# A change to a kernel

A Trainium2 kernel in raw Bass. Each change is traced through the code before it is run; then its result is given, and at the end why.

## The inputs

From the reference program:

~~~python
D_MODEL = 1024
BATCH = 1
SEQ = 256
DEPTH = 2
H_A = 8
DH_A = 128
D_CQ = 256
ROT_A = DH_A // 4
H_IDX = 8
D_IDX = 64
ROT_IDX = D_IDX // 4
TOPK_MAX = 256
Q_BLOCK = 128
ROPE_THETA = 500000.0
MAX_POS_OFFSET = 1024
N_R = 64
H_R = D_MODEL // N_R
D_R = H_R * N_R
LORA_W = 64
LORA_A = 64
LORA_V = 32
LORA_G = 128
GN_EPS = 64e-5
D_FF = ((8 * D_MODEL // 3 + 127) // 128) * 128
CONV_W = 3
LN_EPS = 1e-5
ATT_SIZES = (D_CQ, DH_A, DH_A, D_IDX, H_IDX)
RWKV_SIZES = (D_R, D_R, D_R, LORA_W, LORA_A, LORA_G)
N_ATT = sum(ATT_SIZES)
N_GATE = 2 * D_MODEL
N_RWKV = sum(RWKV_SIZES)
N_IN0 = N_ATT + N_GATE + N_RWKV
N_IN = N_IN0 + LORA_V
kernel_name = 'hybrid_dsa_rwkv7_deepnorm_trunk'
~~~

The reference program's inputs, by name, type and shape:

~~~text
x: float32 [1, 256, 1024]
positions: int32 [1, 256]
w_in0: float32 [1024, 5960]
w_in_rest: float32 [1, 1024, 5992]
b_gate: float32 [2, 2048]
g_cq: float32 [2, 256]
w_uq: float32 [2, 256, 1024]
w_iq: float32 [2, 256, 512]
g_ik: float32 [2, 64]
b_ik: float32 [2, 64]
w_oa: float32 [2, 1024, 1024]
mu_rwkv: float32 [2, 3328]
mu_vres: float32 [1, 32]
w0: float32 [2, 1024]
w2: float32 [2, 64, 1024]
a0: float32 [2, 1024]
a2: float32 [2, 64, 1024]
v0: float32 [1, 1024]
v2: float32 [1, 32, 1024]
g2: float32 [2, 128, 1024]
k_k: float32 [2, 1024]
k_a: float32 [2, 1024]
r_k: float32 [2, 16, 64]
g_lnx: float32 [2, 1024]
b_lnx: float32 [2, 1024]
w_ob: float32 [2, 1024, 1024]
w_out: float32 [2, 1024, 1024]
ln1_g: float32 [2, 1024]
ln1_b: float32 [2, 1024]
w_up: float32 [2, 1024, 5632]
conv_w: float32 [2, 3, 2816]
conv_b: float32 [2, 2816]
w_down: float32 [2, 2816, 1024]
ln2_g: float32 [2, 1024]
ln2_b: float32 [2, 1024]
~~~

## The kernel

This version passes the check below. Parts that the changes do not touch are left out, as marked.

~~~python
import math
from contextlib import ExitStack
import numpy as np
import concourse.bass as bass
from concourse import mybir
F32 = mybir.dt.float32
F32R = mybir.dt.float32r
I32 = mybir.dt.int32
U32 = mybir.dt.uint32
ALU = mybir.AluOpType
ACT = mybir.ActivationFunctionType
AX = mybir.AxisListType.X
P = 128
D = 1024
T = 256
DEPTH = 2
TT = T // P
KB = D // P
# ... lines 19 to 37 left out
GROUPS = 4
GB = KB // GROUPS
# ... lines 40 to 43 left out
GATES_FIRST = 3
GATES_CHUNKS = [1,1,1,2]
LEVEL_GAPS = [[5, 6, 7, 9, 10, 12]] + [[0, 1, 5, 6, 9, 10]] * (GROUPS - 1)
# ... lines 47 to 58 stand in the diff
    return [("rkv", 3 * (g + 1) + t) for t in RKV_ORDER] + gates_of(g)
def gates_of(g):
    start = GATES_FIRST + sum(GATES_CHUNKS[:g])
    return [("gate", i) for i in range(start, start + GATES_CHUNKS[g])]
def pairs_done(g, lev=None, c=None):
    ends = [(p, gap_of(g, 4 * i + 3)) for i, p in enumerate(round_pairs(g))]
# ... lines 65 to 69 left out
def stream_order(layer):
    s = [("att", i) for i in range(5)]
    s += [("lora", 0), ("lora", 1)] + ([("vres", 0)] if layer else [])
# ... lines 73 to 78 left out
    s += [("oa", i) for i in range(KB)] + [("ob", i) for i in range(KB)] + [("out", i) for i in range(KB)]
# ... lines 80 to 83 left out
def rkv_slots(g):
    return [("rkv", 8 * t + GB * g + b) for t in (RKV_ORDER if g else range(3)) for b in range(GB)]
SLOTS = [(l, *s) for l in range(DEPTH) for s in stream_order(l)]
SLOT_AT = {s: n for n, s in enumerate(SLOTS)}
SPLIT = ("oa", "ob", "out", "up", "down")
SPLITS = [s for s in SLOTS if s[1] in SPLIT and not (s[1] == "oa" and s[2] < 2 * OA_EARLY)]
# ... lines 90 to 96 stand in the diff
CPAR = [("b_gate", 16), ("mu", 27), ("w0", 8), ("a0", 8), ("v0", 8), ("k_k", 8), ("k_a", 8), ("r_k", 8),
        ("g_lnx", 8), ("b_lnx", 8), ("g_cq", 2), ("conv_w", 3 * FB), ("conv_b", FB)]
CPAR_AT = {n: sum(w for _, w in CPAR[:i]) for i, (n, _) in enumerate(CPAR)}
# ... lines 100 to 116 left out
    def inc(self, r, name):
        self.next += 1
        assert self.value[r, name] == self.next, (r, name, self.value[r, name], self.next)
        return self.sem, 1
def trunk(nc, x_in, pos_in, stream, lora_in, cpar_in, rpar_in, const_in, masks_in, out, x_dram, v_dram):
    ctx = ExitStack()
    with ctx:
        def sb(name, shape, dt=F32):
            return ctx.enter_context(nc.sbuf_tensor(name, shape, dt))
        rounded = {}
        def sb_or_parts(name, shape):
            with nc.sbuf_tensor(f"{name}_r", shape, F32R) as t:
                pass
            rounded[name] = t
# ... lines 131 to 150 left out
        xT = sb_or_parts("xT", [P, KB, T])
        gates = sb_or_parts("gates", [P, 2 * KB, T])
        yb = sb_or_parts("yb", [P, KB, T])
        oT = sb_or_parts("oT", [P, H_A, T])
        qT = oT
        mid_hi = [sb(f"mid_hi{i}", [P, D], F32R) for i in range(NM)]
        vf = sb("vf", [P, GB, T])
        lora_w = sb("lora_w", [P, 3, D])
        lora = sb("lora", [P, 3, T])
# ... lines 160 to 202 left out
        for name in ("o_hi0", "o_hi1", "yb_hi0", "yb_hi1", "w_hi2", "w_lo2"):
            rounded[name] = sb(name, [P, 4, T], F32R)
        sq = sb("sq", [P, NU, CH])
        akV = sq
        Zs, Qs, S = sb("Zs", [P, GB, CH]), sb("Qs", [P, GB, CH]), sb("S", [P, 2, GB, CH])
# ... lines 208 to 217 left out
        def words(name):
            t = rounded[name]
# ... lines 220 to 222 left out
        def f32(parts):
            return parts.bitcast(F32)
        w_hi = [words(t) for t in ("tha_kkn", "b_k", "w_hi2", "arc0")]
        w_lo = [words(t) for t in ("rs_ks", "vs_dC", "w_lo2", "X_Y")]
        o_hi = [words(t) for t in ("o_hi0", "o_hi1")]
        yb_hi = [words(t) for t in ("yb_hi0", "yb_hi1")]
        mix_hi = [rounded["gates"][:, KB + i, :] for i in range(KB)]
# ... lines 230 to 236 stand in the diff
            return t[i // 4][:, T * (i % 4):T * (i % 4) + T]
        def blocks(t, i, n):
            return t[:, i:i + n, :].rearrange("p a b -> p (a b)")
        YB_RUNS = [[(0, 4), (4, 2)], [(6, 2)]]
        def yb_hi_run(i, n):
            return yb_hi[i // 4][:, T * (i % 4):T * (i % 4 + n)]
        conv = [dA, dB]
        def flat(t):
            return t[:, :, :].rearrange("p a b -> p (a b)")
# ... lines 246 to 270 left out
        x_saved = sem("x_saved")
# ... lines 272 to 280 left out
        def pair_slots(n):
            kind, i = n
            return {"lora": [("lora", 0), ("lora", 1)], "vres": [("vres", 0)],
                    "rkv": [("rkv", 8 * (i % 3) + GB * (i // 3) + b) for b in range(GB)],
                    "gate": [("gate", 2 * i), ("gate", 2 * i + 1)],
                    "oa": [("oa", 2 * i), ("oa", 2 * i + 1)], "ob": [("ob", 2 * i), ("ob", 2 * i + 1)],
                    "up": [("up", i), ("up", FB + i)]}[kind]
        pairs = []
        for l in L2:
            seen = []
            for s in stream_order(l):
                kind, i = s
                n = {"lora": ("lora", 0), "vres": ("vres", 0), "rkv": ("rkv", i % 8 // 2 * 3 + i // 8),
                     "gate": ("gate", i // 2), "oa": ("oa", i // 2), "ob": ("ob", i // 2),
# ... lines 295 to 301 left out
        shifted = ("lora", "vres", "rkv")
        act_dense = Steps(sem("act_dense"), [sum([[n] if n[0] in shifted + ("gate",) else
                                                  [n, (n, "tanh"), (n, "hi")] if n[0] == "up" else []
                                                  for k, n in pairs if k == l], []) for l in L2])
        dve_dense = Steps(sem("dve_dense"), [sum([[n] if n[0] in shifted + ("oa", "ob") else
                                                  [(n, "conv1"), (n, "conv"), (n, "silu"), (n, "whole"), n] if n[0] == "up" else []
                                                  for k, n in pairs if k == l], []) for l in L2])
        def pair_free(l, n):
            return act_dense(l, n) if n[0] == "gate" else dve_dense(l, (n, "whole") if n[0] == "up" else n)
# ... lines 311 to 315 left out
        KB_O = KB - 2 * OA_EARLY
# ... lines 317 to 319 left out
        act_parts = by_layer("act_parts", ["xr"] + parts)
        dve_parts = by_layer("dve_parts", ["xr"] + parts + [f"x{i}" for i in range(4)])
# ... lines 322 to 324 left out
        def mids_by(gap):
            return sum(n <= gap for n in mid_last) + NM
        pe_x = by_layer("pe_x", [f"T{i}" for i in range(4)] + [f"A{k}" for k in range(3)]
                        + [f"U{i}" for i in range(4)] + [f"B{k}" for k in range(3)])
        act_x = by_layer("act_x", [f"T{i}" for i in range(4)] + ["Aax"] + [f"U{i}" for i in range(4)] + ["Bax"])
# ... lines 330 to 334 left out
        act_lora = by_layer("act_lora", ["tanh"])
# ... lines 336 to 379 left out
        def _(sp):
# ... lines 381 to 387 left out
            sp.dma_start(flat(cpar), cpar_in).then_inc(inputs_in, 16)
# ... lines 389 to 393 left out
            def save_x():
                sp.wait_ge(*dve_x(0, "Bn1b"))
                sp.dma_start(x_dram.rearrange("(a p) d -> p a d", p=P), x_tok[:, :, :]).then_inc(x_saved, 16)
            def load_x(l):
                sp.wait_ge(*used(l, "gate", 2 * KB - 1))
                if l:
                    sp.wait_ge(x_saved, 16)
                sp.dma_start(x_tok[:, :, :], (x_dram if l else x_in).rearrange("(a p) d -> p a d", p=P)
                             ).then_inc(x_back, 16)
            between = {SLOT_AT[l, "gate", 2 * KB - 1] + RING: (lambda l=l: load_x(l)) for l in L2}
# ... lines 404 to 429 left out
        def _(pool):
            def small_rows(l):
# ... lines 432 to 435 left out
                pool.dma_start(flat(lora_w), lora_in[l]).then_inc(lora_landed, 16)
# ... lines 437 to 488 left out
        def _(pe):
# ... lines 490 to 493 left out
            def pair_pieces(l, n, rhs):
                d = pair_at[l, n]
                dst = tok(d % 2)
                def piece(b, name, k0):
                    if b == 0 and k0 == 0 and d >= 2:
                        pe.wait_ge(*pair_free(*pairs[d - 2]))
                    if (l, *name) in MID_AT:
                        m = MID_AT[l, *name] % MID_PER_LAYER
                        pe.wait_ge(*dve_mid(l, m))
                        hi, lo = mid_hi[m % NM], rounded["ring"][:, SLOT_AT[l, *name] % RING, :]
                        if n[0] == "oa":
# ... lines 505 to 511 stand in the diff
                        for kb in range(k0, k0 + 4):
                            mm = pe.matmul(dst[:, b, :], w[:, kb * P:kb * P + P], rhs[:, kb, :],
                                           start=(kb == 0), stop=(kb == KB - 1))
# ... lines 515 to 518 left out
            def o_parts(kb):
                return block_of(o_hi, kb), rounded["oT"][:, kb, :]
# ... lines 521 to 527 left out
            def product(dst, left, right, start, stop):
                (lh, ll), (rh, rl) = left, right
# ... lines 530 to 532 left out
            def split_blocks(l, n, rhs):
                d = pair_at[l, n]
                def block(b, name):
# ... lines 536 to 538 left out
                    for kb in range(KB):
                        parts = rhs(kb)
                        if n == ("up", 0) and b == 0 and kb % 2 == 0:
                            pe.wait_ge(*dve_parts(l, f"x{kb // 2}"))
                        mm = product(tok(d % 2)[:, b, :], [x[:, kb * P:kb * P + P] for x in w], parts,
                                     kb == 0, kb == KB - 1)
# ... lines 545 to 559 left out
            def prep_1(r):
                l, g = divmod(r, GROUPS)
                if g == 0:
                    pe.wait_ge(*act_lora(l, "tanh"))
# ... lines 564 to 567 left out
                for b in range(GB):
                    c = (GB * g + b) * P
                    zw = pe.matmul(tok(6)[:, b, :], lora_w[0:64, 0, c:c + P], lora[0:64, 0, :], start=True, stop=True)
                    if b == GB - 1:
                        zw.then_inc(*pe_prep.inc(r, "zw"))
                    za = pe.matmul(tok(7)[:, b, :], lora_w[64:128, 0, c:c + P], lora[64:128, 0, :], start=True, stop=True)
                za.then_inc(*pe_prep.inc(r, "za"))
            def prep_v(r):
                l, g = divmod(r, GROUPS)
                if l:
                    pe.wait_ge(*dve_par(l, "lsig"))
                    pe.wait_ge(*act_prep(r, "thw"))
                    for b in range(GB):
                        c = (GB * g + b) * P
                        mm = pe.matmul(tok(6)[:, b, :], lora_w[:, 2, c:c + P], lora[:, 2, :], start=True, stop=True)
# ... lines 583 to 614 left out
            def bonus(r):
# ... lines 616 to 618 left out
                pe.matmul(bank(6), C["bones"], flat(tmp), start=True, stop=True).then_inc(*pe_bonus.inc(r, "bonus"))
# ... lines 620 to 666 left out
            def wkv(r, fill):
# ... lines 668 to 688 left out
                pe.wait_ge(*(dve_prep(r, "v") if l else dve_dense(l, ("rkv", 3 * g + 2))))
# ... lines 690 to 787 left out
            for l in L2:
                transposed_x(l, "T")
                for c in range(5):
                    w = slot(l, "att", c)
                    n = min(P, N_ATT - c * P)
                    for t in range(TT):
                        dst = bank(2 + t)[:, c * P:c * P + n] if c < 4 else bank(4)[:, t * P:t * P + n]
                        for kb in range(KB):
                            if c == 0 and t == 0 and kb % 2 == 0:
                                pe.wait_ge(*act_x(l, f"T{kb // 2}"))
# ... lines 798 to 886 left out
                oa = [b for i in range(OA_EARLY, 4) for b in split_blocks(l, ("oa", i), o_parts)]
# ... lines 888 to 891 left out
                def yb_parts(kb):
                    if kb in (0, 6):
                        pe.wait_ge(*dve_parts(l, f"yb{kb // 6}"))
# ... lines 895 to 920 left out
                token_major("out", KB, lambda i: (mix_hi[i], mix_lo[i]),
                            lambda i: pe.wait_ge(*dve_parts(l, f"mix{i // 2}")), "A")
# ... lines 923 to 926 left out
                token_major("down", FB, lambda i: (hid_hi[i], hid_lo[i]),
                            lambda i: pe.wait_ge(*dve_dense(l, ("up", i))), "B")
        @block.scalar
        def _(act):
# ... lines 931 to 936 left out
            def mids_up_to(l, end):
                for m in range(act_mid.next - l * MID_PER_LAYER, min(end, MID_PER_LAYER)):
                    k = l * MID_PER_LAYER + m
                    n = SLOT_AT[MIDS[k]]
                    act.wait_ge(landed[n % RING], 16 * (n // RING + 1))
                    if m >= NM:
                        act.wait_ge(*used(*MIDS[k - NM]))
                    act.copy(mid_hi[m % NM][:, :], ring[:, n % RING, :]).then_inc(*act_mid.inc(l, m))
            def rkv(l, g, t):
                r = GROUPS * l + g
                if t == RKV_ORDER[0] and g:
                    act.wait_ge(*dve_prep(r - 1, "rkk"))
                if t == 2 and g:
                    act.wait_ge(*dve_bv(r - 1, "bv"))
                    if l == 0:
                        act.wait_ge(v_saved, 16 * g)
                dst = [rs[:, :, :], ks[:, :, :], vs_own][t]
                shift_scaled(l, ("rkv", 3 * g + t), dst, [8 * t + GB * g + b for b in range(GB)])
            def gate(l, i):
                act.wait_ge(*pair_done(l, ("gate", i)))
                src = tok(pair_at[l, ("gate", i)] % 2)
                for b in range(2):
                    last = act.activation(gates[:, 2 * i + b, :], src[:, b, :], ACT.Tanh, scale=0.5,
                                          bias=dp("hgate", 2 * i + b))
                last.then_inc(*act_dense.inc(l, ("gate", i)))
            def xT_out(l, w):
                for i in range(4):
                    act.wait_ge(*pe_x(l, f"{w}{i}"))
                    dst = xT if w == "T" else xT_hi
                    act.copy(dst[:, 2 * i:2 * i + 2, :], tok(X_BANKS[w][i])).then_inc(*act_x.inc(l, f"{w}{i}"))
            def split_hi(l, m):
# ... lines 968 to 972 left out
                act.copy(w_hi[m % NS], ring[:, n % RING, :]).then_inc(*act_split.inc(l, m))
# ... lines 974 to 976 left out
            def prep_kk(r):
                l, g = divmod(r, GROUPS)
                act.wait_ge(*dve_dense(l, ("rkv", 3 * g + 1)))
                if r:
                    act.wait_ge(*pe_bonus(r - 1, "bonus"))
                for b in range(GB):
                    last = act.activation(tmp[:, b, :], ks[:, b, :], ACT.Square, scale=cp(l, "k_k", GB * g + b))
                last.then_inc(*act_prep.inc(r, "kk2"))
            def prep_tanh(r, what, bias, dst, src):
                g = r % GROUPS
                act.wait_ge(*pe_prep(r, {"thw": "zw", "tha": "za", "thv": "zv"}[what]))
                for b in range(GB):
                    last = act.activation(dst[:, b, :], tok(src)[:, b, :], ACT.Tanh, scale=0.5, bias=dp(bias, GB * g + b))
                last.then_inc(*act_prep.inc(r, what))
            def prep_exp(r):
                g = r % GROUPS
                act.wait_ge(*dve_prep(r, "cp"))
                act.activation(flat(dA), flat(dB), ACT.Exp, scale=-DECAY).then_inc(*act_prep.inc(r, "P"))
                act.activation(flat(dC), flat(dC), ACT.Exp, scale=-DECAY).then_inc(*act_prep.inc(r, "Pp"))
                act.activation(flat(dB), flat(dB), ACT.Exp, scale=DECAY).then_inc(*act_prep.inc(r, "iP"))
                act.wait_ge(*pe_prep(r, "ss"))
                act.wait_ge(*act_prep(r, "tha"))
                for b in range(GB):
                    last = act.activation(tmp[:, b, :], tha[:, b, :], ACT.Identity, scale=dp("hka", GB * g + b),
# ... lines 1001 to 1005 left out
            def y_norm(r):
                l, g = divmod(r, GROUPS)
                act.wait_ge(*pe_yT(r, "yT"))
                for b in range(GB):
                    u = slice(NCH * b, NCH * b + NCH)
                    last = act.activation(yt[:, u, :], unit64(6)[:, u, :], ACT.Identity,
                                          scale=cp(l, "g_lnx", GB * g + b), bias=cp(l, "b_lnx", GB * g + b))
# ... lines 1013 to 1020 left out
            def att_pT(l, g):
                act.wait_ge(*pe_att(l, f"pT{g}"))
                act.copy(pT, ps[:, 6:8, 0:384]).then_inc(*act_att.inc(l, f"pT{g}"))
            def att_o(l, g):
                act.wait_ge(*pe_att(l, f"o{g}"))
                act.copy(oT[:, 2 * g:2 * g + 2, :], tok(6)).then_inc(*act_att.inc(l, f"o{g}"))
            def levels(r, lev):
                for k in range(2):
                    act.wait_ge(*pe_wkv(r, f"W{lev}{k}"))
                    act.copy(W[:, 4 * k:4 * k + 4, :], half64("W", k)).then_inc(*act_wkv.inc(r, f"W{lev}{k}"))
                    mids_up_to(r // GROUPS, mids_by(GAPS * (r % GROUPS) + 1 + 2 * lev + k))
                if lev == 1:
                    act.wait_ge(*pe_wkv(r, "tokK"))
                    act.copy(kt, unit64(5)).then_inc(*act_wkv.inc(r, "tokK"))
# ... lines 1035 to 1039 left out
                    act.copy(akV[:, :, :], unit64(4)).then_inc(*act_wkv.inc(r, "akV"))
                if lev == 2:
# ... lines 1042 to 1044 left out
                    act.copy(ktV[:, :, :], unit64(4)[:, 0:(NCH - 1) * GB, :]).then_inc(*act_wkv.inc(r, "ktV"))
            def chunk(r, c):
                act.wait_ge(*pe_wkv(r, f"Q{c}"))
                act.copy(Qs[:, :, :], step64(3)).then_inc(*act_wkv.inc(r, f"Q{c}"))
            for l in L2:
                r0 = GROUPS * l
                if l:
                    act.wait_ge(v_saved, 16 * GROUPS)
                    act.dma_start(flat(vf), v_dram[0]).then_inc(v_back, 16)
                xT_out(l, "T")
                if l == 0:
# ... lines 1056 to 1061 stand in the diff
                act.copy(p_tok[:, :, 512:N_ATT], bank(4)[:, 0:T].rearrange("p (t n) -> p t n", t=TT)[:, :, 0:N_ATT - 512]
                         ).then_inc(*act_att.inc(l, "p"))
                act.wait_ge(*act_att(l, "p"))
                for t in range(TT):
# ... lines 1066 to 1078 stand in the diff
                    last = act.activation(cqT[:, kb, :], tok(6)[:, kb, :], ACT.Identity, scale=cp(l, "g_cq", kb))
                last.then_inc(*act_att.inc(l, "cqT"))
                act.wait_ge(*pe_att(l, "kT"))
                act.wait_ge(zeroed, 2)
# ... lines 1083 to 1098 stand in the diff
                    last = act.copy(qiT[:, 2 * i:2 * i + 2, :], tok(2 + i))
                last.then_inc(*act_att.inc(l, "qiT"))
                act.wait_ge(*pe_att(l, "qT"))
                for i in range(4):
                    last = act.copy(qT[:, 2 * i:2 * i + 2, :], tok(4 + i))
# ... lines 1104 to 1112 left out
                prep_exp(r0)
                gate(l, 0)
                if l:
# ... lines 1116 to 1124 stand in the diff
                    if r:
                        act.wait_ge(*pe_wkv(r - 1, f"y{NCH - 1}"))
                    act.copy(Y, stack.unsqueeze(1).broadcast_to([P, NU, CH])).then_inc(*act_wkv.inc(r, "resetY"))
                    act.wait_ge(*(dve_prep(r, "v") if l else dve_dense(l, ("rkv", 3 * g + 2))))
                    if l == 0:
                        act.dma_start(v_dram[g], flat(vs_own)).then_inc(v_saved, 16)
                    elif nxt:
                        act.dma_start(flat(vf), v_dram[g + 1]).then_inc(v_back, 16)
                    mids_up_to(l, mids_by(GAPS * g - 1))
                    act.wait_ge(*pe_wkv(r, "V"))
                    act.copy(Vc, unit64(6)).then_inc(*act_wkv.inc(r, "Vc"))
                    act.wait_ge(*pe_wkv(r, "tokB"))
                    act.copy(bt, unit64(7)).then_inc(*act_wkv.inc(r, "tokB"))
                    mids_up_to(l, mids_by(GAPS * g + 1))
                    mids_up_to(l, mids_by(GAPS * g + 3))
                    for lev in range(LEVELS):
# ... lines 1141 to 1144 left out
                        if lev == 3:
# ... lines 1146 to 1148 left out
                            act.copy(gT[:, :, :], tok(7)).then_inc(*act_g.inc(r, "g"))
                            act.wait_ge(*pe_wkv(r, "rkV"))
                            act.copy(yt[:, :, :], unit64(5)).then_inc(*act_wkv.inc(r, "rkV"))
                        for kind, i in pairs_done(g, lev=lev - 1):
                            if kind == "rkv":
                                rkv(l, g + 1, i % 3)
# ... lines 1155 to 1160 left out
                        if not nxt and lev == 4:
                            act.copy(o_hi[0], blocks(oT, 0, 4)).then_inc(*act_parts.inc(l, "o0"))
                    att_o(l, g)
                    if not nxt:
                        act.wait_ge(*act_att(l, f"o{g}"))
                        act.copy(o_hi[1], blocks(oT, 4, 4)).then_inc(*act_parts.inc(l, "o1"))
# ... lines 1167 to 1169 left out
                    for c in range(NCH):
                        mids_up_to(l, mids_by(GAPS * g + 13 + 3 * c))
                        for kind, i in pairs_done(g, c=c - 1):
                            if kind == "gate":
                                gate(l, i)
                            elif kind == "rkv":
                                rkv(l, g + 1, i % 3)
# ... lines 1177 to 1179 left out
                        if c in (1, 2):
                            mids_up_to(l, mids_by(GAPS * g + 15 + 3 * c))
# ... lines 1182 to 1188 left out
                def yb_high(j):
                    act.wait_ge(*dve_y(r0 + GROUPS - 2 + j, "yb"))
                    for i, n in YB_RUNS[j]:
                        last = act.copy(yb_hi_run(i, n), blocks(yb, i, n))
                    last.then_inc(*act_parts.inc(l, f"yb{j}"))
# ... lines 1194 to 1200 left out
                for i in range(4):
                    splits_up_to(l, KB_O + 2 * i + 2 + NS)
                    act.wait_ge(*dve_x(l, f"mix{i}"))
                    act.copy(rounded["gates"][:, KB + 2 * i:KB + 2 * i + 2, :], gates[:, 2 * i:2 * i + 2, :]
                             ).then_inc(*act_parts.inc(l, f"mix{i}"))
                act.wait_ge(x_back, 16 * (l + 1))
                act.mul(flat(x_tok), flat(x_tok), ALPHA).then_inc(*act_x.inc(l, "Aax"))
                splits_up_to(l, KB_O + 2 * KB + NS)
                xT_out(l, "U")
                act.mul(flat(x_tok), flat(x_tok), ALPHA).then_inc(*act_x.inc(l, "Bax"))
                for i in range(FB):
                    n = ("up", i)
                    act.wait_ge(*pair_done(l, n))
                    if i >= 2:
                        act.wait_ge(*dve_dense(l, ("up", i - 2)))
                    c, th = conv[i % 2][:, 0, :], conv[i % 2][:, 1, :]
                    act.activation(c, tok(pair_at[l, n] % 2)[:, 0, :], ACT.Identity, scale=cp(l, "conv_w", 2 * FB + i),
                                   bias=cp(l, "conv_b", i)).then_inc(*act_dense.inc(l, n))
                    splits_up_to(l, KB_O + 2 * KB + 2 * i + 1 + NS)
                    act.wait_ge(*dve_dense(l, (n, "conv")))
                    act.activation(th, c, ACT.Tanh, scale=0.5).then_inc(*act_dense.inc(l, (n, "tanh")))
                    splits_up_to(l, KB_O + 2 * KB + 2 * i + 2 + NS)
                    act.wait_ge(*dve_dense(l, (n, "whole")))
                    act.copy(hid_hi[i], th).then_inc(*act_dense.inc(l, (n, "hi")))
                splits_up_to(l, per_layer)
        @block.vector
        def _(dve):
            def shift_add(l, n, dst, blocks):
                dve.wait_ge(*act_dense(l, n))
                src = tok(pair_at[l, n] % 2)
                for b, m in enumerate(blocks):
                    last = dve.scalar_tensor_tensor(out=dst[:, b, 1:T], in0=src[:, b, 0:T - 1], scalar=cp(l, "mu", m),
                                                    in1=dst[:, b, 1:T], op0=ALU.mult, op1=ALU.add)
                last.then_inc(*dve_dense.inc(l, n))
            def mids_up_to(l, end):
                for m in range(dve_mid.next - l * MID_PER_LAYER, min(end, MID_PER_LAYER)):
                    k = SLOT_AT[MIDS[l * MID_PER_LAYER + m]] % RING
                    dve.wait_ge(*act_mid(l, m))
                    dve.tensor_tensor(rounded["ring"][:, k, :], ring[:, k, :], f32(mid_hi[m % NM][:, :]), ALU.subtract
                                      ).then_inc(*dve_mid.inc(l, m))
            def rkv(l, g, t):
                dst = [rs[:, :, :], ks[:, :, :], vs_own][t]
                shift_add(l, ("rkv", 3 * g + t), dst, [8 * t + GB * g + b for b in range(GB)])
            def rotate(l, name, x1, x2, f0, nf, heads, out1=None, out2=None):
# ... lines 1245 to 1255 left out
                dve.tensor_tensor(o1, t[0], t[1], ALU.subtract)
                return dve.tensor_tensor(o2, t[2], t[3], ALU.add)
            def prep_decay(r):
# ... lines 1259 to 1261 left out
                dve.tensor_scalar(flat(dA), flat(dA), 0.5, 0.5, ALU.mult, ALU.add).then_inc(*dve_prep.inc(r, "s"))
                dve.wait_ge(*dve_prep(r, "s"))
                dve.tensor_tensor_scan(flat(dB), C["scan"], flat(dA), 0.0, ALU.mult, ALU.add).then_inc(*dve_prep.inc(r, "cum"))
                dve.wait_ge(*dve_prep(r, "cum"))
                dve.tensor_tensor(flat(dC), flat(dB), flat(dA), ALU.subtract).then_inc(*dve_prep.inc(r, "cp"))
# ... lines 1267 to 1275 left out
            def prep_v(r):
                if r >= GROUPS:
                    g = r % GROUPS
                    dve.wait_ge(*act_prep(r, "thv"))
                    dve.wait_ge(*dve_dense(r // GROUPS, ("rkv", 3 * g + 2)))
# ... lines 1281 to 1283 left out
                    dve.tensor_tensor(y_bd_free(r), flat(vf), flat(vs_own), ALU.subtract
                                      ).then_inc(*dve_prep.inc(r, "v1"))
                    dve.wait_ge(*dve_prep(r, "v1"))
                    dve.scalar_tensor_tensor(out=y_bd_free(r), in0=flat(thv), scalar=1.0, in1=y_bd_free(r), op0=ALU.add,
                                             op1=ALU.mult).then_inc(*dve_prep.inc(r, "v2"))
                    dve.wait_ge(*dve_prep(r, "v2"))
                    dve.scalar_tensor_tensor(out=flat(vs_own), in0=y_bd_free(r), scalar=0.5, in1=flat(vs_own), op0=ALU.mult,
# ... lines 1291 to 1295 left out
            def prep_keys(r):
# ... lines 1297 to 1304 left out
                dve.tensor_tensor(flat(ks), flat(ks), flat(tmp), ALU.mult).then_inc(*dve_prep.inc(r, "k2"))
                dve.scalar_tensor_tensor(out=flat(tha), in0=flat(tha), scalar=1.0, in1=flat(kkn), op0=ALU.add, op1=ALU.mult
# ... lines 1307 to 1313 left out
            def prep_bk(r):
                dve.wait_ge(*act_prep(r, "iP"))
                dve.wait_ge(*dve_prep(r, "kb"))
                dve.scalar_tensor_tensor(out=flat2(b_of), in0=flat(tha), scalar=-0.5, in1=flat(dB), op0=ALU.mult, op1=ALU.mult
                                         ).then_inc(*dve_prep.inc(r, "bneg"))
                dve.tensor_tensor(flat2(k_of), flat(ks), flat(dB), ALU.mult).then_inc(*dve_prep.inc(r, "kp"))
# ... lines 1320 to 1337 left out
            def grams(r):
# ... lines 1339 to 1342 left out
                turned(r, "X0", X, Y)
                masked(r, "nTrb", nT_rb, 2)
                if r % GROUPS:
# ... lines 1346 to 1355 stand in the diff
                    if lev < LEVELS - 1:
                        dve.wait_ge(*pe_wkv(r, f"XW{lev}{k}"))
                        update(r, X, f"X{lev}{k}", 1, lev, k)
# ... lines 1359 to 1363 left out
                    mids_up_to(r // GROUPS, mids_by(GAPS * (r % GROUPS) + 1 + 2 * lev + k))
# ... lines 1365 to 1401 left out
            def y_out(r):
                g = r % GROUPS
                dve.wait_ge(*act_y(r, "yn"))
                dve.tensor_tensor(flat(yt), flat(yt), flat(bv), ALU.add).then_inc(*dve_y.inc(r, "yb1"))
                dve.wait_ge(*dve_y(r, "yb1"))
                dve.tensor_tensor(flat2(yb[:, GB * g:GB * g + GB, :]), flat(yt), flat(gT), ALU.mult
                                  ).then_inc(*dve_y.inc(r, "yb"))
            def bonus(r):
                dve.wait_ge(*pe_bonus(r, "bonus"))
                dve.tensor_tensor(flat(bv), bank(6), flat(vs_own), ALU.mult).then_inc(*dve_bv.inc(r, "bv"))
# ... lines 1412 to 1434 left out
            def splits_up_to(l, end):
                for m in range(dve_split.next - l * per_layer, min(end, per_layer)):
# ... lines 1437 to 1441 left out
                    dve.tensor_tensor(w_lo[m % NS], ring[:, n % RING, :], f32(w_hi[m % NS]), ALU.subtract
                                      ).then_inc(*dve_split.inc(l, m))
            def mix_rest(l, i):
                dve.wait_ge(*act_parts(l, f"mix{i}"))
                parts = rounded["gates"]
                dve.tensor_tensor(parts[:, 2 * i:2 * i + 2, :], gates[:, 2 * i:2 * i + 2, :],
                                  f32(parts[:, KB + 2 * i:KB + 2 * i + 2, :]), ALU.subtract
                                  ).then_inc(*dve_parts.inc(l, f"mix{i}"))
            def layer_norm(l, w, kind, n):
                s = 0.5 if w == "A" else 1.0
                i = 2 * l + "AB".index(w)
                dve.wait_ge(*act_x(l, f"{w}ax"))
# ... lines 1454 to 1466 left out
                def centered(t):
                    dve.wait_ge(rows_landed, 32 * (i + 1))
                    dve.wait_ge(*dve_x(l, f"{w}mv{t}"))
                    dve.scalar_tensor_tensor(out=x_tok[:, t, :], in0=x_tok[:, t, :], scalar=ln[:, t, 12:13],
                                             in1=lnrow[0], op0=ALU.subtract, op1=ALU.mult).then_inc(*dve_x.inc(l, f"{w}c{t}"))
# ... lines 1472 to 1502 left out
            dve.tensor_scalar(a1, a1, magic, None, ALU.subtract).then_inc(tables_dve, 1)
# ... lines 1504 to 1512 left out
            for l in L2:
                r0 = GROUPS * l
                if l:
                    dve.wait_ge(*act_dense(l - 1, ("gate", 7)))
                dve.tensor_scalar(dp("omu", 0, 27), cp(l, "mu", 0, 27), -1.0, 1.0, ALU.mult, ALU.add)
                for a, b, n in (("hw0", "w0", 8), ("ha0", "a0", 8), ("hv0", "v0", 8), ("hgate", "b_gate", 16), ("hka", "k_a", 8)):
# ... lines 1519 to 1524 stand in the diff
                for t in range(TT):
                    last = dve.bn_stats(ln[:, t, 0:6], p_tok[:, t, C_IK:C_IK + D_IDX])
# ... lines 1527 to 1530 left out
                last.then_inc(*dve_att.inc(l, "kmv"))
                dve.wait_ge(tables, 2)
                kv = p_tok[:, :, C_K:C_K + ROT_A].rearrange("p t (h f) -> p t h f", h=1)
# ... lines 1534 to 1539 stand in the diff
                    last = dve.tensor_scalar(p_tok[:, t, 0:D_CQ], p_tok[:, t, 0:D_CQ], small[:, 8 + t:9 + t], None, ALU.mult)
                last.then_inc(*dve_att.inc(l, "cq"))
                dve.wait_ge(lora_landed, 32 * (l + 1))
                ik = p_tok[:, :, C_IK:C_IK + D_IDX]
                for t in range(TT):
                    last = dve.scalar_tensor_tensor(out=ik[:, t, :], in0=ik[:, t, :], scalar=ln[:, t, 12:13],
                                                    in1=kirow[:, 0:D_IDX], op0=ALU.subtract, op1=ALU.mult)
# ... lines 1547 to 1554 left out
                ikh = ik.rearrange("p t (h f) -> p t h f", h=1)
                rotate(l, "rki", ikh[:, :, :, 0:8], ikh[:, :, :, 8:16], 16, 8, 1,
                       out1=kid[:, :, 0:1, 0:8], out2=kid[:, :, 0:1, 8:16])
# ... lines 1558 to 1568 stand in the diff
                qv = qi_tok.rearrange("p t (h f) -> p t h f", h=H_IDX)
                rotate(l, "rqi", qv[:, :, :, 0:8], qv[:, :, :, 8:16], 16, 8, H_IDX).then_inc(*dve_att.inc(l, "rqi"))
                for j in range(2):
# ... lines 1572 to 1577 stand in the diff
                    dve.wait_ge(*act_att(l, f"s{i}"))
                    heads, t = (range(4 * i, 4 * i + 4), 0) if i < 2 else (range(2 * (i - 2), 2 * (i - 2) + 2), 1)
                    n = P * (t + 1)
# ... lines 1581 to 1607 left out
                def o_low(i):
                    dve.wait_ge(*act_parts(l, f"o{i}"))
                    dve.tensor_tensor(blocks(rounded["oT"], 4 * i, 4), blocks(oT, 4 * i, 4), f32(o_hi[i]), ALU.subtract
                                      ).then_inc(*dve_parts.inc(l, f"o{i}"))
                def gated_o(i):
                    dve.wait_ge(*pair_done(l, ("oa", i)))
                    dve.wait_ge(*act_dense(l, ("gate", 7)))
                    dst = flat2(gates[:, 2 * i:2 * i + 2, :])
                    dve.scalar_tensor_tensor(out=dst, in0=dst, scalar=1.0, in1=bank(pair_at[l, ("oa", i)] % 2), op0=ALU.add,
                                             op1=ALU.mult).then_inc(*dve_dense.inc(l, ("oa", i)))
# ... lines 1618 to 1628 left out
                for g in range(GROUPS):
# ... lines 1630 to 1634 left out
                    for lev in range(LEVELS):
# ... lines 1636 to 1649 left out
                        for kind, i in pairs_done(g, lev=lev - 1):
                            if kind == "rkv":
                                rkv(l, g + 1, i % 3)
# ... lines 1653 to 1659 left out
                    for c in range(NCH):
                        if c:
# ... lines 1662 to 1664 left out
                            mids_up_to(l, mids_by(GAPS * g + 13 + 3 * c))
                            for kind, i in pairs_done(g, c=c - 1):
                                if kind == "oa":
                                    gated_o(i)
                                elif kind == "rkv":
                                    rkv(l, g + 1, i % 3)
# ... lines 1671 to 1677 left out
                        else:
                            mids_up_to(l, mids_by(GAPS * g + 13))
# ... lines 1680 to 1683 left out
                        if c in (1, 2):
                            mids_up_to(l, mids_by(GAPS * g + 15 + 3 * c))
# ... lines 1686 to 1692 left out
                def yb_low(j):
                    dve.wait_ge(*act_parts(l, f"yb{j}"))
# ... lines 1695 to 1697 left out
                    last.then_inc(*dve_parts.inc(l, f"yb{j}"))
# ... lines 1699 to 1711 left out
                for i in range(4):
# ... lines 1713 to 1715 left out
                    dve.scalar_tensor_tensor(out=dst, in0=dst, scalar=1.0, in1=bank(pair_at[l, ("ob", i)] % 2), op0=ALU.add,
                                             op1=ALU.mult).then_inc(*dve_dense.inc(l, ("ob", i)))
                    dve.wait_ge(*dve_dense(l, ("ob", i)))
# ... lines 1719 to 1726 left out
                for i in range(4):
                    dve.wait_ge(*act_x(l, f"U{i}"))
                    dve.tensor_tensor(xT_lo[:, 2 * i:2 * i + 2, :], tok(X_BANKS["U"][i]), f32(xT_hi[:, 2 * i:2 * i + 2, :]), ALU.subtract
                                      ).then_inc(*dve_parts.inc(l, f"x{i}"))
                splits_up_to(l, KB_O + 2 * KB + NS)
                for i in range(FB):
# ... lines 1733 to 1735 left out
                    for k in (1, 2):
                        dve.wait_ge(*(act_dense(l, n) if k == 1 else dve_dense(l, (n, "conv1"))))
                        dve.scalar_tensor_tensor(out=c[:, k:T], in0=src[:, 0, 0:T - k], scalar=cp(l, "conv_w", (2 - k) * FB + i),
                                                 in1=c[:, k:T], op0=ALU.mult, op1=ALU.add
                                                 ).then_inc(*dve_dense.inc(l, (n, "conv1" if k == 1 else "conv")))
                    splits_up_to(l, KB_O + 2 * KB + 2 * i + 1 + NS)
                    dve.wait_ge(*act_dense(l, (n, "tanh")))
                    dve.scalar_tensor_tensor(out=c, in0=th, scalar=1.0, in1=c, op0=ALU.add, op1=ALU.mult
                                             ).then_inc(*dve_dense.inc(l, (n, "silu")))
                    dve.wait_ge(*dve_dense(l, (n, "silu")))
                    dve.scalar_tensor_tensor(out=th, in0=c, scalar=0.5, in1=src[:, 1, :], op0=ALU.mult, op1=ALU.mult
                                             ).then_inc(*dve_dense.inc(l, (n, "whole")))
                    splits_up_to(l, KB_O + 2 * KB + 2 * i + 2 + NS)
                    dve.wait_ge(*act_dense(l, (n, "hi")))
                    dve.tensor_tensor(hid_lo[i], th, f32(hid_hi[i]), ALU.subtract).then_inc(*dve_dense.inc(l, n))
# ... lines 1751 to 1786 left out
def kernel(**inputs):
# ... lines 1788 to 1792 left out
    lora = np.zeros((DEPTH, P, 3, D), np.float32)
# ... lines 1794 to 1830 left out
~~~

## The check

Each version is built for the chip and then run in the instruction-level simulator with its race detector on. The run must end, and the outputs must be finite and agree with the reference within bounds. A version can fail by a data race, a semaphore race, a deadlock, NaN or inf, wrong values, a read of memory that it has not written, or a refusal by the build. The simulator fills memory that was never written with NaN and refuses most reads of bytes that still belong to an earlier tile.

## Change 1, to the kernel above

~~~diff
--- before.py
+++ after.py
@@ -47,12 +47,14 @@
 CHUNK_GAPS = [14, 15, 17, 18, 19, 20, 21, 22, 23, 24]
 OA_EARLY = 2
 RKV_ORDER = (1, 0, 2)
+FIRST_MIDS = 2 + 3 * GB
 GAPS = 14 + 3 * NCH
 LOGITS, Y_BACK, BONUS, PROBS, SQUARES, VALUES = 4, 7, 8, 11, 12, 13
 def gap_of(g, piece):
     return (LEVEL_GAPS[g] + CHUNK_GAPS)[piece]
 def mid_gaps():
-    return [GAPS * g + gap_of(g, i) for g in range(GROUPS) for i in range(1, 4 * len(round_pairs(g)), 2)]
+    return [-GAPS] * FIRST_MIDS + [GAPS * g + gap_of(g, i) for g in range(GROUPS)
+                                   for i in range(1, 4 * len(round_pairs(g)), 2)]
 def round_pairs(g):
     if g + 1 == GROUPS:
         return gates_of(g) + [("oa", i) for i in range(OA_EARLY)]
@@ -90,7 +92,7 @@
 SPLIT_AT = {s: m for m, s in enumerate(SPLITS)}
 NS = 4
 MIDS = [s for s in SLOTS if s[1] == "gate" and s[2] >= 2 * GATES_FIRST or s[1] == "rkv" and s[2] % KB >= GB
-        or s[1] == "oa" and s[2] < 2 * OA_EARLY]
+        or s[1] == "oa" and s[2] < 2 * OA_EARLY or s[1] == "lora" or s[1] == "rkv" and s[2] % KB < GB]
 MID_AT = {s: m for m, s in enumerate(MIDS)}
 NM = 2
 MID_PER_LAYER = len(MIDS) // DEPTH
@@ -230,7 +232,7 @@
         mix_lo = [rounded["gates"][:, i, :] for i in range(KB)]
         xT_hi, xT_lo = rounded["xT"], rounded["oT"]
         xr_hi = rounded["x_tok"][:, :, :].rearrange("p a b -> p (a b)")
-        xr_lo = rounded["xT"]
+        xr_lo = [rounded[f"yb_hi{j}"] for j in range(2)]
         hid_hi = [words(t)[:, T * i:T * i + T] for t in ("yb_hi0", "yb_hi1", "o_hi0", "o_hi1", "nT_rb", "ak_rk") for i in range(4)]
         hid_lo = ([rounded["gates"][:, i, :] for i in range(2 * KB)] + [rounded["yb"][:, i, :] for i in range(KB)])
         def block_of(t, i):
@@ -505,7 +507,7 @@
                             pe.wait_ge(*dve_parts(l, f"o{k0 // 4}"))
                         for kb in range(k0, k0 + 4):
                             c = slice(kb * P, kb * P + P)
-                            right = o_parts(kb) if n[0] == "oa" else (xr_hi[:, kb * T:kb * T + T], xr_lo[:, kb, :])
+                            right = o_parts(kb) if n[0] == "oa" else (xr_hi[:, kb * T:kb * T + T], xr_lo[kb // 4][:, kb % 4, :])
                             mm = product(dst[:, b, :], (hi[:, c], lo[:, c]), right, kb == 0, kb == KB - 1)
                     else:
                         w = slot(l, *name)
@@ -1056,6 +1058,11 @@
                     act.wait_ge(tables, 1)
                     act.activation(sines[:, 0, :, :], ang[:, 0, :, :], ACT.Sin)
                     act.activation(sines[:, 1, :, :], ang[:, 1, :, :], ACT.Sin).then_inc(tables, 1)
+                if l:
+                    act.wait_ge(x_saved, 16)
+                act.wait_ge(*act_x(l, "T3"))
+                act.copy(xr_hi, flat(xT)).then_inc(*act_parts.inc(l, "xr"))
+                mids_up_to(l, NM)
                 act.wait_ge(*used(l, "att", 4))
                 for t in range(TT):
                     act.copy(p_tok[:, t, 0:512], bank(2 + t))
@@ -1066,13 +1073,12 @@
                     last = act.activation(scratch[:, t * D_CQ:t * D_CQ + D_CQ], p_tok[:, t, 0:D_CQ], ACT.Square,
                                           accum_out=small[:, t:t + 1])
                 last.then_inc(*act_att.inc(l, "ssq"))
+                mids_up_to(l, 4)
                 act.wait_ge(*dve_par(l, "dpar"))
                 shift_scaled(l, ("lora", 0), lora[:, 0:2, :], [24, 25])
-                act.wait_ge(*dve_dense(l, ("lora", 0)))
-                act.activation(lora[0:64, 0, :], lora[0:64, 0, :], ACT.Tanh)
-                act.activation(lora[:, 1, :], lora[:, 1, :], ACT.Tanh, scale=0.5).then_inc(*act_lora.inc(l, "tanh"))
                 if l:
                     shift_scaled(l, ("vres", 0), lora[:, 2:3, :], [26])
+                mids_up_to(l, 6)
                 rkv(l, 0, 0)
                 act.wait_ge(*pe_att(l, "cqT"))
                 for kb in range(2):
@@ -1083,16 +1089,21 @@
                 act.copy(kT[:, :], bank(7)[:, 0:T])
                 act.copy(kiT[q64(0), 0, :], bank(7)[q64(0), T:2 * T])
                 act.copy(kiT[q64(1), 1, :], bank(7)[q64(1), T:2 * T]).then_inc(*act_att.inc(l, "kT"))
+                act.wait_ge(*dve_dense(l, ("lora", 0)))
+                act.activation(lora[0:64, 0, :], lora[0:64, 0, :], ACT.Tanh)
+                act.activation(lora[:, 1, :], lora[:, 1, :], ACT.Tanh, scale=0.5).then_inc(*act_lora.inc(l, "tanh"))
                 rkv(l, 0, 1)
                 act.wait_ge(*used(l, "iq", 0))
                 for t in range(TT):
                     last = act.copy(qi_tok[:, t, :], bank(2 + t))
                 last.then_inc(*act_att.inc(l, "qi"))
+                mids_up_to(l, 7)
                 for j in range(2):
                     act.wait_ge(*used(l, "uq", j))
                     for t in range(TT):
                         last = act.copy(q_tok[j][:, t, :], bank(4 + 2 * j + t))
                     last.then_inc(*act_att.inc(l, f"q{j}"))
+                    mids_up_to(l, FIRST_MIDS)
                 rkv(l, 0, 2)
                 act.wait_ge(*pe_att(l, "qiT"))
                 for i in range(2):
@@ -1116,9 +1127,6 @@
                     prep_tanh(r0, "thv", "hv0", thv, 6)
                 for i in range(1, GATES_FIRST):
                     gate(l, i)
-                if l:
-                    act.wait_ge(x_saved, 16)
-                act.copy(xr_hi, flat(xT)).then_inc(*act_parts.inc(l, "xr"))
                 for g in range(GROUPS):
                     r = r0 + g
                     nxt = g + 1 < GROUPS
@@ -1346,10 +1354,6 @@
                     mids_up_to(r // GROUPS, mids_by(GAPS * (r % GROUPS) - 1) - 1)
                 dve.wait_ge(*pe_wkv(r, "gramK"))
                 masked(r, "akrk", ak_rk, 4)
-                if r % GROUPS == 0:
-                    l = r // GROUPS
-                    dve.wait_ge(*act_parts(l, "xr"))
-                    dve.tensor_tensor(flat(xr_lo), flat(xT), f32(xr_hi), ALU.subtract).then_inc(*dve_parts.inc(l, "xr"))
                 mids_up_to(r // GROUPS, mids_by(GAPS * (r % GROUPS) + 2))
             def level(r, lev):
                 for k in range(2):
@@ -1519,6 +1523,12 @@
                     dve.tensor_scalar(dp(a, 0, n), cp(l, b, 0, n), 0.5, None, ALU.mult)
                 dve.tensor_scalar(dp("omhka", 0, 8), cp(l, "k_a", 0, 8), -0.5, 1.0, ALU.mult, ALU.add
                                   ).then_inc(*dve_par.inc(l, "dpar"))
+                dve.wait_ge(*act_parts(l, "xr"))
+                for j in range(2):
+                    last = dve.tensor_tensor(xr_lo[j][:, :, :].rearrange("p a b -> p (a b)"), blocks(xT, 4 * j, 4),
+                                             f32(xr_hi[:, 4 * T * j:4 * T * j + 4 * T]), ALU.subtract)
+                last.then_inc(*dve_parts.inc(l, "xr"))
+                mids_up_to(l, NM)
                 dve.wait_ge(*act_att(l, "p"))
                 dve.tensor_scalar(p_tok[:, :, C_IW:C_IW + H_IDX], p_tok[:, :, C_IW:C_IW + H_IDX],
                                   H_IDX ** -0.5 * D_IDX ** -0.5, None, ALU.mult).then_inc(*dve_att.inc(l, "wi"))
@@ -1534,6 +1544,7 @@
                 if l:
                     dve.wait_ge(*act_y(r0 - 1, "yn"))
                 rotate(l, "rk", kv[:, :, :, 0:16], kv[:, :, :, 16:32], 0, 16, 1).then_inc(*dve_att.inc(l, "rk"))
+                mids_up_to(l, 4)
                 shift_add(l, ("lora", 0), lora[:, 0:2, :], [24, 25])
                 dve.wait_ge(*pool_att(l, "rs"))
                 for t in range(TT):
@@ -1558,11 +1569,12 @@
                 dve.tensor_copy(kid[:, :, 0, 16:64], ik[:, :, 16:64]).then_inc(kid_half, 1)
                 dve.wait_ge(kid_half, l + 1)
                 dve.tensor_copy(kid[:, :, 1, :], kid[:, :, 0, :]).then_inc(*dve_att.inc(l, "rki"))
+                if l:
+                    shift_add(l, ("vres", 0), lora[:, 2:3, :], [26])
+                mids_up_to(l, 6)
+                rkv(l, 0, 0)
                 dve.wait_ge(*act_lora(l, "tanh"))
                 dve.tensor_scalar(lora[:, 1, :], lora[:, 1, :], 0.5, 0.5, ALU.mult, ALU.add)
-                if l:
-                    shift_add(l, ("vres", 0), lora[:, 2:3, :], [26])
-                rkv(l, 0, 0)
                 dve.tensor_copy(vtmp[:, 0:1], const[:, 0:1]).then_inc(*dve_par.inc(l, "lsig"))
                 rkv(l, 0, 1)
                 dve.wait_ge(*act_att(l, "qi"))
@@ -1572,6 +1584,7 @@
                     dve.wait_ge(*act_att(l, f"q{j}"))
                     dve.wait_ge(*dve_att(l, "rqi" if j == 0 else "rq0"))
                     qv = q_tok[j].rearrange("p t (h f) -> p t h f", h=4)
+                    mids_up_to(l, 7 + j)
                     rotate(l, f"rq{j}", qv[:, :, :, 0:16], qv[:, :, :, 16:32], 0, 16, 4).then_inc(*dve_att.inc(l, f"rq{j}"))
                 rkv(l, 0, 2)
                 for i in range(6):
~~~

### Trace

1. The hunks in order.
 - Constants: `FIRST_MIDS = 2 + 3 * GB`, and `mid_gaps()` gains that many entries of `-GAPS`.
 - `MIDS` gains the lora slots and the rkv slots of round 0.
 - `xr_lo` moves from `rounded["xT"]` to the pair `yb_hi0`, `yb_hi1`; the PE operand index follows.
 - ACT writes `xr_hi` after `T3`, issues mids 0–1, and later mids up to 4, 6, 7 and 8; the lora tanh moves behind `kT`; the old `xr` copy goes.
 - DVE: the `xr_lo` subtraction leaves `grams` and goes behind `dpar`; mids at NM, 4, 6 and 7 + j; the vres and rkv0 `shift_add` move ahead of the tanh wait.

2. Counts. GB is 8 / 4 = 2, so FIRST_MIDS is 8: two lora slots plus rkv slots with `s[2] % KB` in {0, 1}, which are 0, 1, 8, 9, 16, 17. GB is defined above the new line. `vres` is not a mid, so both layers gain 8 and `len(MIDS) // DEPTH` stays exact. `rkv_slots(0)` uses `range(3)`, so ACT's ends read: lora = m 0, 1; rkv0 = 2, 3; rkv1 = 4, 5; rkv2 = 6, 7. `-GAPS` lies below the first query `mids_by(-1)`, which becomes 8 + 2 = 10. Before, it was 0 + 2. Mids 8 and 9 therefore take the place of the former 0 and 1, and later counts all shift by 8.

3. Who writes the operands of the PE mid branch? It waits `dve_mid(l, m)`, then reads `mid_hi[m % NM]`, the ring slot, `xr_hi` and `xr_lo`. DVE issues both `xr_lo` subtractions and then `mids_up_to(l, NM)`, and the subtractions wait `act_parts(l, "xr")`. The Trainium skill calls VectorE's queue strict FIFO, and the existing `last.then_inc` loops use the same completion order. So `dve_mid(l, 0)` covers `xr_lo`, and through it `xr_hi`. No read precedes its write.

4. Shapes. `xr_lo[j]` is [P, 4, 256], flattened to 1024. `blocks(xT, 4 * j, 4)` is 1024, and `xr_hi[:, 4*T*j:4*T*j+4*T]` covers 0–1023 and 1024–2047 of a 2048-column view. PE takes kb 0 at [0][:, 0], kb 5 at [1][:, 1], kb 7 at [1][:, 3]. All are SBUF operands, legal on VectorE and as a moving operand. These indices agree.

5. Does the early `xr_hi` overwrite x_tok bytes still needed? ACT waits `act_x(l, "T3")`, which follows `pe_x T3`; the skill says matmuls complete in program order, so all four transpose steps have read x_tok. In layer 1 the save DMA is covered by `act.wait_ge(x_saved, 16)`. `load_x` waits for gate 15 to be used, after the last x product. The overwrite is ordered.

6. Could the earlier `x_saved` wait lock up? `save_x` waits `dve_x(0, "Bn1b")`, an end-of-layer-0 event. Its place in the SP stream is left out. The att products read xT and need none of the new work, so SP loads held only by att uses can still advance. A placement behind uses of lora would be a cycle, but no printed line puts it there. This is a remaining uncertainty.

7. Are `yb_hi0` and `yb_hi1` free for the whole span? Layer-0 `hid_hi` uses them until down. The layer-1 `xr_lo` write follows ACT's `xr`, then T3, then PE transposes issued after down, so those reads are complete. At the other end `yb_high` writes them after the group loop. Gates 6 and 7 are the last x products; ACT's `gate` waits `pair_done` for each within group 3, before `yb_high`. The oa mids take `o_parts`. Lifetimes are disjoint on printed lines; aliases in the omitted allocation lines cannot be judged.

8. Is the ACT/PE/DVE order cyclic with only two `mid_hi` buffers? m = 0, 1 need only landed slots; DVE subtracts them before its wait for `p`, so PE can do lora. m = 2, 3 on ACT wait `used` of lora 0 and 1; DVE's `mids_up_to(l, 4)` comes before its lora `shift_add`, and ACT's `shift_scaled` comes after its own mids 4. ACT mids 4, 5 wait `used` of rkv0. PE's rkv0 needs dve_mid 2, 3 and, in layer 1, `pair_free` of lora, which is the DVE `shift_add` whose ACT half was already issued. No cycle here.

9. Continuing: rkv1 on PE needs dve_mid 4, 5. DVE reaches `mids_up_to(l, 6)` after `rki` and, in layer 1, after vres `shift_add`; ACT issued `("vres", 0)` before its own mids 6. In layer 1 rkv1's pair two earlier is vres, and DVE's vres `shift_add` stands before the tanh wait. Then DVE waits tanh; ACT reaches tanh after `cqT` and `kT`, which need `cq`, `rk` and `rki`, all earlier on DVE. That closes it.

10. m = 6 waits `used` of rkv1's first slot, already past since ACT ran `rkv(l, 0, 1)`. m = 7 is issued at j = 0 after q0. DVE takes 6 at j = 0 after waiting q0, and 7 at j = 1 after waiting q1; ACT's q1 follows m = 7. At j = 1 ACT's loop range is empty. rkv2 on PE then proceeds. The middle PE order is left out, but the ACT sequence shows rkv2 after the uq copies.

11. Moved tanh: ACT still waits `dve_dense(l, ("lora", 0))` before it, DVE still waits `act_lora` before the half-scale, and `lsig` still follows both that and vres. `prep_1` and `prep_v` keep their waits. The step counters hold: `xr` is first in both parts lists, dve_dense goes lora, vres, rkv0, rkv1, and act_att keeps p, ssq, cqT, kT, qi.

12. Ring reuse and numbers. DVE overwrites the slot with the low part after `act_mid`; ACT's next write into `mid_hi` waits PE `used`, and PE had waited `dve_mid`, so DVE's read of it is done. In layer 1, m = 0 lacks a `used` wait but follows T3, behind layer 0's last oa mid. xT is no longer overwritten, so vres and gates 0–5 read whole values. Products use hi and lo parts through the existing `product`.

13. Weighing. The riskiest new access is `xr_lo` in the yb_hi buffers: its early end is closed by `act.wait_ge(*act_x(l, "T3"))`, its late end by ACT's `pair_done` in `gate` before `yb_high`. What remains is the unseen place of `save_x` and unseen aliases. The forecast is a pass.

Verdict before the run: it passes the check (chance of passing: 80 in 100).

### Result

The version passed the check. It also gave the right result on a Trainium2 chip.

## Why change 1 passed

A near version failed with a data race:

~~~text
RaceCondition: Single-core race (core 0)
READ(xT) without proper synchronization with prior op WRITE(xT) which is Activation instruction #1, but this READ is only synchronized with Activation instructions through #0.
Prior Instruction I-10897 : ACT TensorCopy wait:S[pe_x]>=1 out=[dt.float32@xT_set:[[2048, 128], [1, 512]]] in=[dt.float32@ps_set:[[4096, 128], [1, 512]]]  update:S[act_x]++1
Current Instruction I-10907 : ACT TensorCopy out=[dt.float32r@x_tok_r_set:[[2048, 128], [1, 2048]]] in=[dt.float32@xT_set:[[2048, 128], [1, 2048]]]  update:S[act_parts]++1
~~~

From that version to this one:

~~~diff
--- before.py
+++ after.py
@@ -1061,4 +1061,5 @@
                 if l:
                     act.wait_ge(x_saved, 16)
+                act.wait_ge(*act_x(l, "T3"))
                 act.copy(xr_hi, flat(xT)).then_inc(*act_parts.inc(l, "xr"))
                 mids_up_to(l, NM)
~~~

The easiest break is the new place of `act.copy(xr_hi, flat(xT))`. It now stands soon after ACT's own `xT_out(l, "T")`, whose four copies write xT, and it reads all 2048 columns of xT. Program order on ACT does not count as synchronization for the race detector; the copies' increments of `act_x` must be waited on.

The line that keeps it right is `act.wait_ge(*act_x(l, "T3"))`, the only line that the near version lacks. `T3` is the last of the four steps, and the skill gives ScalarE's queue as strict FIFO, so its count covers all four writes.

The near run shows what happens without it: the WRITE(xT) is an ACT copy of 512 columns from PSUM that waits `pe_x` at 1 and increments `act_x`, so likely the `T0` copy of layer 0. The READ is the 2048-column copy into `x_tok_r` that increments `act_parts`, and it is "only synchronized with Activation instructions through #0". The rule comes from the message: a read on ACT must be synchronized with ACT's own earlier write, here by a wait on the writer's semaphore.

DVE's subtraction, which also reads xT, waits `act_parts` `xr` and so inherits that order. Before the change the copy stood after `gate(l, i)`, far behind xT's writes; ACT's wait on `used(l, "att", 4)` had already ordered it there, since PE's att matmuls wait on `act_x`.

The trace in hindsight. Step 5 decided it, with step 13: both quote the `T3` wait. Step 5 uses it for PE's reads of x_tok, the write-after-read side. The danger that the near run shows is ACT reading xT after ACT's own writes, and no step states that pair; step 13 ties the line to the early end of the yb_hi buffers. So the closing line is right and its main duty is missed. The counts recompute: 2 + 3 * 2 = 8, and `mids_by(-1)` is 8 + 2 = 10. Step 6 (place of `save_x` in the SP stream), step 7 (aliases) and step 10 (PE order) rested on left-out lines; the pass settles these doubts for the simulator, and the correct chip run agrees.

To carry over. When a copy is moved up close to the same engine's writes of its source, check for a wait on the last writer's semaphore, because program order on that engine does not satisfy the race detector.
